# A change to a kernel

A Trainium2 kernel in Tile. Each change is traced through the code before it is run; then its result is given, and at the end why.

## The inputs

From the reference program:

~~~python
D_MODEL = 1024
BATCH = 1
SEQ = 1024
DEPTH = 2
MEM_LEN = 256
Q_BLOCK = 128
MAX_GROUPS = 8
N_BRANCHES = 4
BRANCH_WIDTH = 256
MLA_HEADS = 4
MLA_NOPE = 64
MLA_ROPE = 32
MLA_V = 64
MLA_Q_RANK = 384
MLA_KV_RANK = 256
ROPE_THETA = 10000.0
SB_HEADS = 4
SB_HEAD_DIM = 64
FOX_HEADS = 4
FOX_HEAD_DIM = 64
MEM_HEADS = 4
MEM_HEAD_DIM = 64
MERGE_RANK = 128
RMS_EPS = 1e-6
LN_EPS = 1e-5
DEEPNORM_ALPHA = (2 * DEPTH) ** 0.25
DEEPNORM_BETA = (8 * DEPTH) ** -0.25
IN_SPLITS = (
    MLA_Q_RANK,
    MLA_KV_RANK,
    MLA_ROPE,
    3 * SB_HEADS * SB_HEAD_DIM,
    3 * FOX_HEADS * FOX_HEAD_DIM,
    FOX_HEADS,
    MEM_HEADS * MEM_HEAD_DIM,
    N_BRANCHES * BRANCH_WIDTH,
    MERGE_RANK,
)
IN_WIDTH = sum(IN_SPLITS)
kernel_name = "hybrid_mla_stickbreak_fox_memory_deepnorm"
_drawn_inputs = setup_inputs
def setup_inputs(seed: int = 0) -> dict:
    key = jax.random.key(seed)
    ks = jax.random.split(key, 16)
    f32 = jnp.float32
    def nrm(k, shape, scale):
        return jax.random.normal(k, shape, f32) * scale
    x = nrm(ks[0], (BATCH, SEQ, D_MODEL), 1.0)
    mem = nrm(ks[1], (BATCH, MEM_LEN, D_MODEL), 1.0)
    offsets = jax.random.randint(ks[2], (BATCH, 1), 0, 4096, dtype=jnp.int32)
    positions = (jnp.arange(SEQ, dtype=jnp.int32)[None, :] + offsets).astype(jnp.int32)
    w_in = nrm(ks[3], (DEPTH, D_MODEL, IN_WIDTH), D_MODEL ** -0.5)
    mla_q_norm = 1.0 + nrm(ks[4], (DEPTH, MLA_Q_RANK), 0.02)
    mla_w_qb = nrm(ks[5], (DEPTH, MLA_Q_RANK, MLA_HEADS * (MLA_NOPE + MLA_ROPE)), MLA_Q_RANK ** -0.5)
    mla_kv_norm = 1.0 + nrm(ks[6], (DEPTH, MLA_KV_RANK), 0.02)
    mla_w_kvb = nrm(ks[7], (DEPTH, MLA_KV_RANK, MLA_HEADS * (MLA_NOPE + MLA_V)), MLA_KV_RANK ** -0.5)
    fox_forget_bias = jax.random.uniform(ks[8], (DEPTH, FOX_HEADS), f32, 1.0, 4.0)
    w_mem_kv = nrm(ks[9], (DEPTH, D_MODEL, 2 * MEM_HEADS * MEM_HEAD_DIM), D_MODEL ** -0.5)
    w_merge_up = nrm(ks[10], (DEPTH, MERGE_RANK, N_BRANCHES * D_MODEL), MERGE_RANK ** -0.5)
    w_branch = nrm(ks[11], (DEPTH, N_BRANCHES, BRANCH_WIDTH, D_MODEL), BRANCH_WIDTH ** -0.5 * DEEPNORM_BETA)
    w_out = nrm(ks[12], (DEPTH, D_MODEL, D_MODEL), D_MODEL ** -0.5 * DEEPNORM_BETA)
    ln_gain = 1.0 + nrm(ks[13], (DEPTH, D_MODEL), 0.02)
    ln_bias = nrm(ks[14], (DEPTH, D_MODEL), 0.02)
    return {"x": x, "mem": mem, "positions": positions, "w_in": w_in,
            "mla_q_norm": mla_q_norm, "mla_w_qb": mla_w_qb,
            "mla_kv_norm": mla_kv_norm, "mla_w_kvb": mla_w_kvb,
            "fox_forget_bias": fox_forget_bias, "w_mem_kv": w_mem_kv,
            "w_merge_up": w_merge_up, "w_branch": w_branch, "w_out": w_out,
            "ln_gain": ln_gain, "ln_bias": ln_bias}
def setup_inputs(seed=0):
    import zlib
    import numpy as np
    out = dict(_drawn_inputs(seed))
    spreads = {}
    factors = {'mem': 7.113,
     'mla_q_norm': 8.0,
     'mla_w_qb': 6.643,
     'mla_kv_norm': 8.0,
     'mla_w_kvb': 5.13,
     'fox_forget_bias': 4.014,
     'w_mem_kv': 6.679}
    for name, (base, spread) in spreads.items():
        noise = np.random.default_rng([zlib.crc32(name.encode()), seed]).standard_normal(out[name].shape)
        drawn = base * np.exp(spread * noise) if base else spread * noise
        out[name] = __import__('jax').numpy.asarray(drawn.astype(out[name].dtype))
    for name, factor in factors.items():
        out[name] = (out[name] * factor).astype(out[name].dtype)
    return out
~~~

## The kernel

This version passes the check below. Parts that the changes do not touch are left out, as marked.

~~~python
from contextlib import ExitStack
import numpy as np
import concourse.bass as bass
import concourse.tile as tile
from concourse import mybir
from concourse._compat import with_exitstack
from concourse.masks import make_identity
F32 = mybir.dt.float32
F32R = mybir.dt.float32r
I32 = mybir.dt.int32
AF = mybir.ActivationFunctionType
ALU = mybir.AluOpType
AX = mybir.AxisListType
PSUM = bass.MemoryType.PSUM
DRAM = bass.MemoryType.DRAM
P = 128
D = 1024
S = 1024
DEPTH = 2
AHEAD = 2
LAG = 2
Q_ORDER = (3, 0, 2, 1)
NB = S // P
KT = D // P
MEM = 256
QR, KVR, ROPE = 384, 256, 32
HALF = 512
BIG = float(2.0**100)
ALPHA = float((2 * DEPTH) ** 0.25)
SB0 = QR + KVR + ROPE
FOX0 = SB0 + 768
FF0 = FOX0 + 768
# ... lines 33 to 37 left out
TWO_PI = 2.0 * np.pi
ALL = slice(0, P)
def two_pi_parts():
    parts, rest = [], TWO_PI
    for bits in (8, 9, 10):
        e = int(np.floor(np.log2(rest)))
        q = 2.0 ** (e - bits + 1)
        c = np.floor(rest / q) * q
        parts.append(float(c))
        rest -= c
    parts.append(float(np.float32(rest)))
    return parts
@with_exitstack
def decoder_trunk(ctx: ExitStack, tc: tile.TileContext, x, mem, positions, w_in, mla_q_norm, mla_w_qb,
                  mla_kv_norm, mla_w_kvb, fox_forget_bias, w_mem_kv, w_merge_up, w_branch, w_out,
                  ln_gain, ln_bias, out, dump=None):
    nc = tc.nc
    act, dve, pool, pe = nc.scalar, nc.vector, nc.gpsimd, nc.tensor
    cp = ctx.enter_context(tc.tile_pool(name="cp", bufs=1))
    up = ctx.enter_context(tc.tile_pool(name="up", bufs=62))
    wp = ctx.enter_context(tc.tile_pool(name="wp", bufs=7))
    rp = ctx.enter_context(tc.tile_pool(name="rp", bufs=3))
    hp = ctx.enter_context(tc.tile_pool(name="hp", bufs=4))
    tp = ctx.enter_context(tc.tile_pool(name="tp", bufs=2))
    sp = ctx.enter_context(tc.tile_pool(name="sp", bufs=8))
    pst = ctx.enter_context(tc.tile_pool(name="pst", bufs=2, space=PSUM))
    psj = ctx.enter_context(tc.tile_pool(name="psj", bufs=4, space=PSUM))
    psy = ctx.enter_context(tc.tile_pool(name="psy", bufs=2, space=PSUM))
    dp = ctx.enter_context(tc.tile_pool(name="dp", bufs=1, space=DRAM))
    uid = [0]
    def nm(s):
        uid[0] += 1
        return f"{s}_{uid[0]}"
    def U(s, dt=F32R):
        return up.tile([P, HALF], dt, tag="U", name=nm(s))
    def W(s, w=S):
        if w <= HALF:
            return U(s, F32)[:, :w]
        return wp.tile([P, S], F32, tag="W", name=nm(s))[:, :w]
    def TMP(s="tmp"):
        return tp.tile([P, HALF], F32, tag="tmp", name=nm(s))
    def SM(s, n=1):
        return sp.tile([P, 16], F32, tag="sm", name=nm(s))[:, :n]
    def PJ(s="pj"):
        return psj.tile([P, HALF], F32, tag="pj", name=nm(s))
    def PT(s="pt"):
        return pst.tile([P, HALF], F32, tag="pt", name=nm(s))
    def PS(s="sc"):
        return psj.tile([P, HALF], F32, tag="pj", name=nm(s))
    def f(ap):
        return ap.bitcast(F32)
    table_load = [None]
    table_users = []
    def after(later, earlier):
        tc.add_manual_dep(later.ins, earlier.ins.name,
                          mybir.DependencyInfo(mybir.DependencyClass.NoSync, mybir.DependencyReason.DATA), reason="table")
    def tfn(*args, **kw):
        i = act.activation(*args, **kw)
        if table_load[0] is not None:
            after(i, table_load[0])
        table_users.append(i)
    table_name = [None]
    def table(name):
        if name == table_name[0]:
            return
        table_name[0] = name
        i = act.preload_act_table_set(name)
        for u in table_users:
            after(i, u)
        table_users.clear()
        table_load[0] = i
    def split_evac(src, h, l, scale=None):
        if scale is None:
            act.copy(h, src)
            dve.tensor_tensor(l, src, f(h), ALU.subtract)
        else:
            act.activation(h, src, AF.Copy, scale=scale)
            dve.scalar_tensor_tensor(l, src, scale, f(h), ALU.mult, ALU.subtract)
    def split_pool(src, h, l):
        pool.tensor_scalar(h, src, 1.0, 1.0, ALU.mult, ALU.mult)
        pool.tensor_tensor(l, src, f(h), ALU.subtract)
    ident = cp.tile([P, P], F32, name="ident")
    make_identity(nc, ident)
    ident_r = cp.tile([P, P], F32R, name="ident_r")
    act.copy(ident_r, ident)
    mask = cp.tile([P, S], F32, name="mask")
    pool.memset(mask, 0.0)
    pool.affine_select(mask[:, S - P:], mask[:, S - P:], [[-1, P]], ALU.is_ge, -BIG, base=0, channel_multiplier=1)
    strict = cp.tile([P, P], F32, name="strict")
    pool.memset(strict, 0.0)
    pool.affine_select(strict, strict, [[-1, P]], ALU.is_gt, -BIG, base=0, channel_multiplier=1)
    strict_r = cp.tile([P, P], F32R, name="strict_r")
    act.copy(strict_r, strict)
    ones = cp.tile([P, P], F32, name="ones")
    pool.memset(ones, 1.0)
    tri = cp.tile([P, P], F32, name="tri")
    pool.affine_select(tri, ones, [[1, P]], ALU.is_ge, 0.0, base=0, channel_multiplier=-1)
    xs = dp.tile([S, D], F32, name="xs")
    ckv_d = dp.tile([S, KVR], F32, name="ckv_d")
    cq_d = dp.tile([QR, S], F32, name="cq_d")
    y_d = dp.tile([2 * KVR, S], F32, name="y_d")
    def rsqrt(dst, m, n):
        t = SM("rs_t", n)
        tfn(t, m, AF.Ln)
        tfn(dst, t, AF.Exp, scale=-0.5)
        dve.tensor_tensor(t, dst, dst, ALU.mult)
        dve.tensor_tensor(t, t, m, ALU.mult)
        dve.tensor_scalar(t, t, -0.5, 1.5, ALU.mult, ALU.add)
        dve.tensor_tensor(dst, dst, t, ALU.mult)
    xT = {}
    def transpose_x(half, tiles):
        for k in range(KT):
            ps = PT("xtp") if k % 2 else PJ("xtp")
            for t in range(4):
                pe.transpose(ps[:, t * P:(t + 1) * P], tiles[t](k), ident)
            h, l = U("xTh"), U("xTl")
            split_evac(ps, h, l)
            xT[(k, half)] = (h, l)
            yield
    def wload(src, nk, c0, cols, queue=None):
# ... lines 158 to 160 left out
        for k0 in range(0, nk, per):
            n = min(per, nk - k0)
            raw = rp.tile([P, HALF], F32, tag="wr", name=nm("wr"))[:, :n * cols].rearrange("p (k c) -> p k c", c=cols)
            nc.sync.dma_start(raw, v[:, k0:k0 + n, c0:c0 + cols])
            wh = hp.tile([P, HALF], F32R, tag="wh", name=nm("wh"))[:, :n * cols].rearrange("p (k c) -> p k c", c=cols)
            wl = hp.tile([P, HALF], F32R, tag="wl", name=nm("wl"))[:, :n * cols].rearrange("p (k c) -> p k c", c=cols)
            split_pool(raw, wh, wl)
            for k in range(n):
                res.append((wh[:, k, :], wl[:, k, :]))
        return res
    def wload_u(src, nk, c0, cols, tag):
        res = []
        for k in range(nk):
            raw = rp.tile([P, HALF], F32, tag="wr", name=nm("wr"))[:, :cols]
            nc.sync.dma_start(raw, src[k * P:(k + 1) * P, c0:c0 + cols])
            wh, wl = U(tag + "h")[:, :cols], U(tag + "l")[:, :cols]
            split_pool(raw, wh, wl)
            res.append((wh, wl))
        return res
    def passes(ps, stat, mov, nk):
        for k in range(nk):
            (ah, al), (bh, bl) = stat[k], mov[k]
            pe.matmul(ps, ah, bh, start=k == 0, stop=False)
            pe.matmul(ps, ah, bl, start=False, stop=False)
            pe.matmul(ps, al, bh, start=False, stop=k == nk - 1)
            yield
    pending = []
    class Stream:
        def __init__(self):
            self.todo = []
            self.ready = []
            self.pieces = 0
        def add(self, src, nk, c0, cols=P):
            self.todo.append((src, nk, c0, cols))
        def pull(self):
            while self.todo and self.pieces < 2:
                src, nk, c0, cols = self.todo.pop(0)
                n = -(-nk * cols // HALF)
                self.ready.append((n, wload(src, nk, c0, cols)))
                self.pieces += n
        def get(self):
            if not self.ready:
                self.pull()
            n, r = self.ready.pop(0)
            self.pieces -= n
            self.pull()
            return r
    st = Stream()
    def xmov(half):
        return [xT[(k, half)] for k in range(KT)]
    def proj(evac):
        w = st.get()
        for half in range(2):
            ps = PJ()
            yield from passes(ps, w, xmov(half), KT)
            evac(ps, half)
    def stack_pair(dst, scale, order="hl"):
        def evac(ps, half):
            a, b = U("opA"), U("opB")
            for t, r0 in ((a, 0), (b, 64)):
                lo = 64 - r0
                act.activation(t[r0:r0 + 64, :], ps[r0:r0 + 64, :], AF.Copy, scale=scale)
                dve.scalar_tensor_tensor(t[lo:lo + 64, :], ps[r0:r0 + 64, :], scale, f(t[r0:r0 + 64, :]),
                                         ALU.mult, ALU.subtract)
            dst[0].append(a)
            dst[1].append(b)
        return evac
    def v_from_T(vT, nblk):
        v = []
        for b0 in range(0, nblk, 4):
            n = min(4, nblk - b0)
            ps = PT("vtp")
            for b in range(n):
                pe.transpose(ps[:, b * P:(b + 1) * P], vT[b0 // 4][:, b * P:(b + 1) * P], ident)
            for b in range(0, n, 2):
                t = U("v").rearrange("p (b h c) -> p b h c", b=2, h=2)
                s = ps[:, b * P:(b + 2) * P].rearrange("p (b h c) -> p b h c", b=2, h=2)
                act.copy(t[:, :, :, 0:64], s)
                dve.tensor_tensor(t[:, :, :, 64:128], s, f(t[:, :, :, 0:64]), ALU.subtract)
                v += [t[:, 0], t[:, 1]]
        return v
    def stream_qkv(base, pair):
        for i in range(3):
            st.add(w_in_l[0], KT, base + 256 * i + pair * P)
    def pair_qkv(op, scale):
        op["q"], op["k"] = ([], []), ([], [])
        yield from proj(stack_pair(op["q"], scale))
        yield from proj(stack_pair(op["k"], 1.0))
        vT = [None, None]
        def evac(ps, half):
            vT[half] = U("vT", F32)
            act.copy(vT[half], ps)
        yield from proj(evac)
        op["v"] = v_from_T(vT, NB)
        yield
    def swapped(q, head, qg):
        s2 = tp.tile([P, 256], F32R, tag="s2", name=nm("s2"), bufs=3)
        src = q[head][qg // 2][:, (qg % 2) * 256:(qg % 2) * 256 + 256]
        nc.sync.dma_start(f(s2[0:64, :]), f(src[64:128, :]))
        nc.sync.dma_start(f(s2[64:128, :]), f(src[0:64, :]))
        return s2
    class Unit:
        def __init__(self, op, head, qg, kind, aux=None):
            self.op, self.head, self.qg, self.kind, self.aux = op, head, qg, kind, aux
            self.p = []
        def prep(self):
            self.s2 = swapped(self.op["q"], self.head, self.qg)
        def qk(self, o, i, kk, c0, n, diagonal):
            op, h, qg = self.op, self.head, self.qg
            c = (qg % 2) * 256 + i * P
            sbm = self.kind == "sb" and diagonal
            mla = self.kind == "mla"
            pe.matmul(o, op["q"][h][qg // 2][:, c:c + P], kk, start=True, stop=False)
            pe.matmul(o, self.s2[:, i * P:(i + 1) * P], kk, start=False, stop=not (mla or sbm))
            if mla:
                pe.matmul(o, op["qpe"][h][qg // 2][:, c:c + P], op["kpe"][c0 // HALF][:, :n], start=False, stop=True)
            if sbm:
                pe.matmul(o[:, n - P:n], ident_r, strict_r, start=False, stop=True)
        def scores(self):
# ... lines 280 to 299 left out
            for i in range(2):
# ... lines 301 to 337 left out
                dve.reciprocal(sm, sm)
                pool.tensor_scalar(p, p, sm, 1.0, ALU.mult, ALU.mult)
                self.p.append(p)
        def chunks(self):
            if self.kind == "mem":
                return [[(0, 0, 0), (1, 1, 0)]]
            g = self.qg
            return [[(2 * j, 0, 0), (2 * j + 1, 1, 0)] for j in range(g)] + [[(2 * g, 1, 0), (2 * g + 1, 0, 1)]]
        def values(self):
            chs = self.chunks()
            for j, ch in enumerate(chs):
                pt = PT()
                lo = HALF
                for b, s, q0 in ch:
                    for i in range(q0, 2):
                        c = s * 256 + i * P
                        lo = min(lo, c)
                        pe.transpose(pt[:, c:c + P], self.p[i][:, b * P:(b + 1) * P], ident)
                ph = tp.tile([P, HALF], F32R, tag="ph", name=nm("ph"), bufs=LAG + 1)
                pl = tp.tile([P, HALF], F32R, tag="pl", name=nm("pl"), bufs=LAG + 1)
                split_evac(pt[:, lo:], ph[:, lo:], pl[:, lo:])
                yield
                products.append((self, j, len(chs), ch, ph, pl))
                if len(products) > LAG:
                    product()
                    yield
        def add_heads(self):
            y = self.y
            yt = self.op["y"][self.qg // 2]
            c = (self.qg % 2) * 256
            r0 = 64 * self.head
            t = TMP("yc")
            act.copy(t[r0:r0 + 64, :256], y[64 - r0:128 - r0, :])
            dve.tensor_tensor(yt[r0:r0 + 64, c:c + 256], y[r0:r0 + 64, :], t[r0:r0 + 64, :256], ALU.add)
    products = []
    def product():
        u, j, n_ch, ch, ph, pl = products.pop(0)
        if j == 0:
            u.y = psy.tile([P, HALF], F32, tag="y", name=nm("y"))[:, :256]
        seq = [(b, s, q0, ph) for b, s, q0 in ch] + [(b, s, q0, pl) for b, s, q0 in reversed(ch)]
        for n, (b, s, q0, src) in enumerate(seq):
            pe.matmul(u.y[:, q0 * P:256], u.op["v"][b][:, u.head, :], src[:, s * 256 + q0 * P:s * 256 + 256],
                      start=j == 0 and n == 0, stop=j == n_ch - 1 and n == len(seq) - 1)
        if j == n_ch - 1:
            u.add_heads()
    def chain(*gens):
        for g in gens:
            yield from g
    def weave(main, side, every, finish=True):
        for n, _ in enumerate(main):
            yield
            if n % every == every - 1:
                next(side, None)
        yield from side if finish else ()
    def drain(g):
        for _ in g:
            pass
    def steps(g, n):
        for _ in range(n):
            if next(g, 0) == 0:
                return
    flight = []
    def flush():
        for u in flight:
            drain(u.values())
        flight.clear()
        while products:
            product()
    def run(units, filler, total):
        order = list(units)
        gaps = sum(len(u.chunks()) * 2 + (1 if u.kind == "mem" else 2 + 2 * (u.qg // 2)) for u in units)
        done = [0, 0]
        def gap():
            done[0] += 1
            want = done[0] * total // gaps
            steps(filler, want - done[1])
            done[1] = want
        for i, u in enumerate(order):
            if i == 0:
                u.prep()
            if i + 1 < len(order):
                order[i + 1].prep()
            for _ in u.scores():
                gap()
            flight.append(u)
            if len(flight) > AHEAD:
                for _ in flight.pop(0).values():
                    gap()
        drain(filler)
    w_in_l = [None]
    def x_tiles(src, half, between=lambda q: None):
        qs = []
        v = src[half * HALF:(half + 1) * HALF, :].rearrange("(t p) c -> p t c", p=P)
        for q in range(4):
            xt = W("xn").rearrange("p (t c) -> p t c", t=4)
            nc.sync.dma_start(xt, v[:, :, q * 256:(q + 1) * 256])
            qs.append(xt)
            between(q)
        return [lambda k, t=t: qs[k // 2][:, t, (k % 2) * P:(k % 2) * P + P] for t in range(4)]
    late_x = [lambda: transpose_x(1, x_tiles(x[0], 1))]
    wA = []
    wA_raw = []
    wF = [None]
    def load_wA(layer, k0, k1):
        if k0 == 0:
            wF[0] = tp.tile([P, KT, 4], F32, tag="wF", name=nm("wF"), bufs=1)
            nc.sync.dma_start(wF[0], w_in[layer, :, FF0:FF0 + 4].rearrange("(k p) c -> p k c", p=P))
        for k in range(k0, k1):
            raw = U("wAr", F32)[:, :292]
            nc.sync.dma_start(raw[:, :288], w_in[layer, k * P:(k + 1) * P, QR:QR + 288])
            dve.tensor_copy(raw[:, 288:292], wF[0][:, k, :])
            wA_raw.append(raw)
    def split_wA():
        while wA_raw:
            raw = wA_raw.pop(0)
            wh, wl = U("wAh")[:, :292], U("wAl")[:, :292]
            act.copy(wh, raw)
            pool.tensor_tensor(wl, raw, f(wh), ALU.subtract)
            wA.append((wh, wl))
    first_x = transpose_x(0, x_tiles(x[0], 0, lambda q: load_wA(0, 2 * q, 2 * q + 2)))
    drain(weave(first_x, (split_wA() for _ in range(1)), 2))
    pos_i = cp.tile([P, NB], I32, name="pos_i")
    nc.sync.dma_start(pos_i, positions.rearrange("o (b p) -> p (o b)", p=P), allow_slow_non_contiguous=True)
    pos_f = cp.tile([P, NB], F32, name="pos_f")
    dve.tensor_copy(pos_f, pos_i)
    inv = cp.tile([P, 16], F32, name="inv")
    freqs = (10000.0 ** (-np.arange(0, ROPE, 2, dtype=np.float64) / ROPE)).astype(np.float32)
    for j in range(16):
        pool.memset(inv[:, j:j + 1], float(freqs[j]))
    cosT = cp.tile([P, NB, 16], F32, name="cosT")
    sinT = cp.tile([P, NB, 16], F32, name="sinT")
    ang = up.tile([P, NB, 16], F32, tag="U", name="ang")
    turns = up.tile([P, NB, 16], F32, tag="U", name="turns")
# ... lines 471 to 486 left out
    for layer in range(DEPTH):
        w_in_l[0] = w_in[layer]
        last_layer = layer == DEPTH - 1
        xsrc = x[0] if layer == 0 else xs
        table("natural_log_exp_and_others")
        if layer:
            load_wA(layer, 4, KT)
        split_wA()
        stream_qkv(FOX0, 0)
        st.pull()
        ckv = [U("ckv", F32).rearrange("p (b c) -> p b c", b=2) for _ in range(4)]
        kpn = tp.tile([P, NB, ROPE], F32, tag="kpn", name=nm("kpn"), bufs=1)
        fn = tp.tile([P, NB, 4], F32, tag="fn", name=nm("fn"), bufs=1)
# ... lines 500 to 513 left out
        fb = tp.tile([P, 4], F32, tag="fb", name=nm("fb"), bufs=1)
# ... lines 515 to 517 left out
        lf = tp.tile([P, NB, 4], F32, tag="lf", name=nm("lf"), bufs=1)
# ... lines 519 to 527 left out
        c_nat = tp.tile([P, NB, 4], F32, tag="cn", name=nm("cn"), bufs=1)
        pre = tp.tile([P, NB, 4], F32, tag="pre", name=nm("pre"), bufs=1)
# ... lines 530 to 542 left out
        rot = tp.tile([P, NB, ROPE], F32, tag="rot", name=nm("rot"), bufs=1)
        rt2 = tp.tile([P, NB, 16], F32, tag="rt2", name=nm("rt2"), bufs=1)
        def rope(dst, src, cs, sn, t, mul):
            x1, x2 = src[..., 0:16], src[..., 16:32]
            mul(dst[..., 0:16], x1, cs, ALU.mult)
            mul(t, x2, sn, ALU.mult)
            mul(dst[..., 0:16], dst[..., 0:16], t, ALU.subtract)
            mul(dst[..., 16:32], x1, sn, ALU.mult)
            mul(t, x2, cs, ALU.mult)
            mul(dst[..., 16:32], dst[..., 16:32], t, ALU.add)
        rope(rot, kpn, cosT, sinT, rt2, pool.tensor_tensor)
        def ckb_for(hg):
            t = W("ckb")
            for half in range(2):
                ps = PS("ckp")
                for b in range(4):
                    pe.transpose(ps[:, b * P:(b + 1) * P], c_nat[:, 4 * half + b, hg:hg + 1].broadcast_to((P, P)), ident)
                act.copy(t[:, half * HALF:(half + 1) * HALF], ps)
            return t
        def fox_units(op, pair):
            us = []
            for h in range(2):
                cell = []
                def aux(h=h, cell=cell):
                    if not cell:
                        cell.append(ckb_for(2 * pair + h))
                    return cell[0], c_nat, 2 * pair + h
                us += [Unit(op, h, g, "fox", aux) for g in Q_ORDER]
            return us
        def new_op():
            return {"y": [U("y", F32), U("y", F32)]}
        def units(op, kind):
            return [Unit(op, h, g, kind) for h in range(2) for g in Q_ORDER]
        ys = {}
# ... lines 577 to 579 left out
        def evac_mr(ps, half):
            mr[half] = U("mr", F32)
            act.copy(mr[half], ps)
        gq = tp.tile([P, 3], F32, tag="gq", name=nm("gq"), bufs=1)
        gk = tp.tile([P, 2], F32, tag="gk", name=nm("gk"), bufs=1)
# ... lines 585 to 588 left out
        def cq_proj():
            for i in range(3):
                def evac(ps, half):
                    t = U("cq", F32)
                    act.copy(t, ps)
                    cq[i][half] = t
                    if i == 0:
                        sq[half] = U("sq", F32)
                        pool.tensor_tensor(sq[half], t, t, ALU.mult)
                    else:
                        q2 = TMP("q2")
                        pool.tensor_tensor(q2, t, t, ALU.mult)
                        pool.tensor_tensor(sq[half], sq[half], q2, ALU.add)
                yield from proj(evac)
        def cq_norm():
            ss = SM("ssq", NB)
            ps = PT("ssp")
            for b in range(NB):
                pe.matmul(ps[:, 2 * b:2 * b + 1], sq[b // 4][:, (b % 4) * P:(b % 4) * P + P], ones[:, 0:1], start=True, stop=True)
            dve.tensor_scalar(ss, ps[:, 0:16].rearrange("p (b t) -> p b t", t=2)[:, :, 0], 1.0 / QR, 1e-6, ALU.mult, ALU.add)
            yield
            rq = SM("rq", NB)
            rsqrt(rq, ss, NB)
            yield
            yield
            for half in range(2):
                ps = PT("rqb")
                for b in range(4):
                    c = 4 * half + b
                    pe.transpose(ps[:, b * P:(b + 1) * P], rq[:, c:c + 1].broadcast_to((P, P)), ident)
                for i in range(3):
                    t = cq[i][half]
                    dve.scalar_tensor_tensor(t, t, gq[:, i:i + 1], ps, ALU.mult, ALU.mult)
                    nc.sync.dma_start(cq_d[i * P:(i + 1) * P, half * HALF:(half + 1) * HALF], t)
                yield
        mo = [{}, {}]
        def mem_prep():
            m2 = []
            for b in range(2):
                t = W("memn")
                nc.sync.dma_start(t, mem[0, b * P:(b + 1) * P, :])
                m2.append(t)
            memT = []
            for k0 in range(0, KT, 2):
                ps = PT("mtp")
                for k in range(2):
                    for b in range(2):
                        pe.transpose(ps[:, k * 256 + b * P:k * 256 + (b + 1) * P], m2[b][:, (k0 + k) * P:(k0 + k + 1) * P], ident)
                h, l = U("memh"), U("meml")
                split_evac(ps, h, l)
                for k in range(2):
                    memT.append((h[:, k * 256:(k + 1) * 256], l[:, k * 256:(k + 1) * 256]))
                yield
            for pair in range(2):
                w = st.get()
                ps = PJ("mk")
                yield from passes(ps[:, :MEM], w, memT, KT)
                a = U("mk")
                ks = (a[:, 0:MEM], a[:, MEM:])
                for t, r0 in zip(ks, (0, 64)):
                    lo = 64 - r0
                    act.copy(t[r0:r0 + 64, :], ps[r0:r0 + 64, :MEM])
                    dve.tensor_tensor(t[lo:lo + 64, :], ps[r0:r0 + 64, :MEM], f(t[r0:r0 + 64, :]), ALU.subtract)
                mo[pair]["k"] = ks
                w = st.get()
                ps = PJ("mv")
                yield from passes(ps[:, :MEM], w, memT, KT)
                t = TMP("mvT")
                act.copy(t[:, :MEM], ps[:, :MEM])
                mo[pair]["v"] = v_from_T([t], 2)
                yield
        gt = {}
        def gate(n, pair):
            def evac(ps, half):
                t = U("gate", F32)
                tfn(t, ps, AF.Tanh, scale=0.5)
                dve.scalar_tensor_tensor(t, t, 1.0, ps, ALU.add, ALU.mult)
                if (n, pair) in ys:
                    y = ys[(n, pair)][half]
                    pool.tensor_tensor(y, y, t, ALU.mult)
                    if n != 2:
                        r = (0 if n == 1 else KVR) + pair * P
                        nc.sync.dma_start(y_d[r:r + P, half * HALF:(half + 1) * HALF], y)
                        ys[(n, pair)][half] = None
                else:
                    gt[(n, pair, half)] = t
            yield from proj(evac)
        drain(pair_qkv(fox[0], SC64))
        stream_qkv(FOX0, 1)
        stream_qkv(SB0, 0)
        fox[0].update(new_op())
        ys[(2, 0)] = fox[0]["y"]
        run(fox_units(fox[0], 0), pair_qkv(fox[1], SC64), 49)
        fox[1].update(new_op())
        ys[(2, 1)] = fox[1]["y"]
        stream_qkv(SB0, 1)
        run(fox_units(fox[1], 1), pair_qkv(sb[0], SC64), 49)
        sb[0].update(new_op())
        ys[(1, 0)] = sb[0]["y"]
        for i in range(3):
            st.add(w_in_l[0], KT, i * P)
        st.add(w_in_l[0], KT, MR0)
        run(units(sb[0], "sb"), pair_qkv(sb[1], SC64), 49)
        sb[1].update(new_op())
        ys[(1, 1)] = sb[1]["y"]
        for pair in range(2):
            st.add(w_mem_kv[layer], KT, pair * P)
            st.add(w_mem_kv[layer], KT, 256 + pair * P)
        for pair in range(2):
            mo[pair]["q"] = ([], [])
            st.add(w_in_l[0], KT, MQ0 + pair * P)
        run(units(sb[1], "sb"), chain(cq_proj(), weave(proj(evac_mr), cq_norm(), 4)), 70)
        for n, pair in ((2, 0), (2, 1), (1, 0), (1, 1), (3, 0), (3, 1), (0, 0), (0, 1)):
            st.add(w_in_l[0], KT, GZ0 + n * 256 + pair * P)
        drain(mem_prep())
        drain(proj(stack_pair(mo[0]["q"], SC64)))
        table("exp_and_others")
        for pair in range(2):
            mo[pair].update(new_op())
        run(units(mo[0], "mem") + units(mo[1], "mem"), chain(proj(stack_pair(mo[1]["q"], SC64)), gate(2, 0), gate(2, 1), gate(1, 0), gate(1, 1)), 80)
        for pair in range(2):
            ys[(3, pair)] = mo[pair]["y"]
        flush()
        drain(chain(gate(3, 0), gate(3, 1)))
        wkv_h, wkv_l = [], []
        for k in range(2):
            raw = rp.tile([P, HALF], F32, tag="wr", name=nm("wr"))
            nc.sync.dma_start(raw, mla_w_kvb[layer, k * P:(k + 1) * P, :])
            h, l = U("wkvh"), U("wkvl")
            sv = raw.rearrange("p (h t c) -> p t h c", h=4, t=2)
            hv, lv = (t.rearrange("p (t h c) -> p t h c", t=2, h=4) for t in (h, l))
            split_pool(sv, hv, lv)
            wkv_h.append(h)
            wkv_l.append(l)
        ckvT = {}
        for half in range(2):
            cks = []
            for b in range(0, 4, 2):
                t = U("ckv", F32).rearrange("p (b c) -> p b c", b=2)
                r = (4 * half + b) * P
                nc.sync.dma_start(t, ckv_d[r:r + 2 * P, :].rearrange("(b p) c -> p b c", p=P))
                cks += [t[:, 0], t[:, 1]]
            for k in range(2):
# ... lines 732 to 734 left out
                h, l = U("ckTh"), U("ckTl")
                split_evac(ps, h, l, gk[:, k:k + 1])
                ckvT[(k, half)] = (h, l)
        del cks
        t4 = wp.tile([P, NB, 4, ROPE], F32R, tag="W", name=nm("t4"))
        rotb = rot.unsqueeze(2).broadcast_to((P, NB, 2, ROPE))
        act.copy(t4[:, :, 0:2, :], rotb)
        dve.tensor_tensor(t4[:, :, 2:4, :], rotb, f(t4[:, :, 0:2, :]), ALU.subtract)
        kpe = []
        for half in range(2):
            ps = PT("kpT")
            for b in range(4):
                pe.transpose(ps[:, b * P:(b + 1) * P], f(t4[:, 4 * half + b]).rearrange("p a c -> p (a c)"), ident)
            t = U("kpe")
            act.copy(t, ps)
            kpe.append(t)
        drain(chain(gate(0, 0), gate(0, 1)))
        xT.clear()
        ml = [{"q": ([], []), "k": ([], [])} for _ in range(2)]
        def wsl(h, l, n, c0):
            return [(h[k][:, c0:c0 + P], l[k][:, c0:c0 + P]) for k in range(n)]
        def mla_k(pair):
            for half in range(2):
                ps = PJ()
                yield from passes(ps, wsl(wkv_h, wkv_l, 2, pair * P), [ckvT[(k, half)] for k in range(2)], 2)
                stack_pair(ml[pair]["k"], 1.0)(ps, half)
        def mla_v(pair):
            vT = []
            for half in range(2):
                ps = PJ()
                yield from passes(ps, wsl(wkv_h, wkv_l, 2, 256 + pair * P), [ckvT[(k, half)] for k in range(2)], 2)
                t = U("vT", F32)
                act.copy(t, ps)
                vT.append(t)
            ml[pair]["v"] = v_from_T(vT, NB)
            yield
        qpe = [[], [], [], []]
        cqT = [[], []]
        t4s = [[], []]
        def load_cq(half):
            for k in range(3):
                t = U("cq", F32)
                nc.sync.dma_start(t, cq_d[k * P:(k + 1) * P, half * HALF:(half + 1) * HALF])
                h, l = U("cqh"), U("cql")
                split_evac(t, h, l)
                cqT[half].append((h, l))
        def mla_q(half):
            for pair in range(2):
                ps = PJ()
                yield from passes(ps, wsl(wq_h, wq_l, 3, pair * P), cqT[half], 3)
                stack_pair(ml[pair]["q"], SC96)(ps, half)
        def mla_qpe(half):
            ps = PJ("qpe")
            for b in range(4):
                toks = [tuple(t[:, b * P:(b + 1) * P] for t in cqT[half][k]) for k in range(3)]
                yield from passes(ps[:, b * P:(b + 1) * P], toks, wsl(wq_h, wq_l, 3, 256), 3)
            src = ps.rearrange("p (b h c) -> p b h c", b=4, h=4)
            qr = U("qr", F32).rearrange("p (b h c) -> p b h c", b=4, h=4)
            qt = TMP("qt")[:, :256].rearrange("p (b h c) -> p b h c", b=4, h=4)
            cs, sn = (t[:, 4 * half:4 * half + 4].unsqueeze(2).broadcast_to((P, 4, 4, 16)) for t in (cosT, sinT))
            rope(qr, src, cs, sn, qt, dve.tensor_tensor)
            pool.tensor_scalar(qr, qr, SC96, 1.0, ALU.mult, ALU.mult)
            for b2 in range(2):
                t4 = wp.tile([P, 2, 4, 4, ROPE], F32R, tag="W", name=nm("qt4"))
                for b in range(2):
                    t = t4[:, b]
                    qb_ = qr[:, 2 * b2 + b].unsqueeze(2).broadcast_to((P, 4, 2, ROPE))
                    act.copy(t[:, :, 0::2, :], qb_)
                    dve.tensor_tensor(t[:, :, 1::2, :], qb_, f(t[:, :, 0::2, :]), ALU.subtract)
                    t4s[half].append(t)
            yield
        def mla_qpT(half):
            for h in range(4):
                pt = PT("qpT")
                for b in range(4):
                    pe.transpose(pt[:, b * P:(b + 1) * P], f(t4s[half][b][:, h]).rearrange("p a c -> p (a c)"), ident)
                o = U("qpe")
                act.copy(o, pt)
                qpe[h].append(o)
            yield
        load_cq(0)
        wq_h, wq_l = [], []
        for k in range(3):
            raw = rp.tile([P, HALF], F32, tag="wr", name=nm("wr"))
            nc.sync.dma_start(raw[:, :384], mla_w_qb[layer, k * P:(k + 1) * P, :])
            h, l = U("wqh"), U("wql")
            sv = raw[:, :384].rearrange("p (h c) -> p h c", h=4)
            for c0, c1, d0 in ((0, 64, 0), (64, 96, 256)):
                n = 4 * (c1 - c0)
                hv, lv = (t[:, d0:d0 + n].rearrange("p (h c) -> p h c", h=4) for t in (h, l))
                split_pool(sv[:, :, c0:c1], hv, lv)
            wq_h.append(h)
            wq_l.append(l)
        drain(chain(mla_k(0), mla_qpe(0)))
        load_cq(1)
        drain(chain(mla_k(1), mla_q(0), mla_qpT(0), mla_qpe(1), mla_v(0), mla_q(1), mla_qpT(1), mla_v(1)))
        for pair in range(2):
            ml[pair]["kpe"] = kpe
            ml[pair]["qpe"] = [qpe[2 * pair], qpe[2 * pair + 1]]
        yb = {}
        def split_y(n):
            for pair in range(2):
                for half in range(2):
                    y = ys[(n, pair)][half]
                    if y is None:
                        y = U("y", F32)
                        r = (0 if n == 1 else KVR) + pair * P
                        nc.sync.dma_start(y, y_d[r:r + P, half * HALF:(half + 1) * HALF])
                    h, l = U("ybh"), U("ybl")
                    split_evac(y, h, l, 0.25)
                    yb[(n, pair, half)] = (h, l)
                del ys[(n, pair)]
        acc = {}
        merged = {}
        def stream_merge(n):
            for ct in range(KT):
                if ct % 2 == 0:
                    st.add(w_merge_up[layer], 1, n * D + ct * P, 2 * P)
                    st.add(w_branch[layer, n], 2, ct * P, 2 * P)
        def merge(n, first, final):
            if first:
                for half in range(2):
                    h, l = U("mrh"), U("mrl")
                    split_evac(mr[half], h, l)
                    mr[half] = (h, l)
            split_y(n)
            for ct in range(KT):
                if ct % 2 == 0:
                    wu2, wb2 = st.get(), st.get()
                wu, wb = ([tuple(t[:, (ct % 2) * P:(ct % 2) * P + P] for t in w) for w in w2] for w2 in (wu2, wb2))
                for half in range(2):
                    pg = PJ("pg")
                    drain(passes(pg, wu, [mr[half]], 1))
                    t = TMP("mg")
                    tfn(t, pg, AF.Tanh, scale=0.5)
                    yield
                    pb = PJ("pb")
                    drain(passes(pb, wb, [yb[(n, pr, half)] for pr in range(2)], 2))
                    if first:
                        acc[(ct, half)] = U("acc", F32)
                        dve.scalar_tensor_tensor(acc[(ct, half)], t, 1.0, pb, ALU.add, ALU.mult)
                    else:
                        a = acc[(ct, half)]
                        dve.scalar_tensor_tensor(t, t, 1.0, pb, ALU.add, ALU.mult)
                        dve.tensor_tensor(a, a, t, ALU.add)
                        if final:
                            h, l = U("mgh"), U("mgl")
                            split_evac(a, h, l)
                            merged[(ct, half)] = (h, l)
                            del acc[(ct, half)]
                    yield
            for pr in range(2):
                for half in range(2):
                    del yb[(n, pr, half)]
        for n in (2, 1, 3):
            stream_merge(n)
        for pair in range(2):
            ml[pair].update(new_op())
        mg = chain(merge(2, True, False), merge(1, False, False), merge(3, False, False))
        run(units(ml[0], "mla") + units(ml[1], "mla"), mg, 96)
        flush()
        stream_merge(0)
        for pair in range(2):
            for half in range(2):
                y = ml[pair]["y"][half]
                pool.tensor_tensor(y, y, gt[(0, pair, half)], ALU.mult)
            ys[(0, pair)] = ml[pair]["y"]
        gt.clear()
        drain(merge(0, False, True))
        del mr
        table("natural_log_exp_and_others")
        gb = []
        for src in (ln_gain, ln_bias):
            t = W("lnp")
            nc.sync.dma_start(t, src[layer].partition_broadcast(P))
            gb.append(t)
        stats = tp.tile([P, NB, 2, 6], F32, tag="bst", name=nm("bst"), bufs=1)
        res = {}
        nat = {}
        def ln(t):
# ... lines 915 to 923 left out
            for half, c in enumerate(cs):
                dve.scalar_tensor_tensor(o[:, c], res.pop((t, half)), mv[:, 0:1], gb[0][:, c], ALU.subtract, ALU.mult)
            for c in cs if t == NB - 1 else [slice(0, D)]:
                dve.scalar_tensor_tensor(o[:, c], o[:, c], r, gb[1][:, c], ALU.mult, ALU.add)
                nc.sync.dma_start(dst[t * P:(t + 1) * P, c], o[:, c])
            nat[t] = o
        early_x = [iter(())]
        for col in range(2):
            wo = wload_u(w_out[layer], KT, col * HALF, HALF, "wo")
            for t in range(NB):
                xr = U("xr", F32)
                nc.sync.dma_start(xr, xsrc[t * P:(t + 1) * P, col * HALF:(col + 1) * HALF])
                ps = PJ("po")
                toks = [tuple(m[:, (t % 4) * P:(t % 4) * P + P] for m in merged[(k, t // 4)]) for k in range(KT)]
                drain(weave(passes(ps, toks, wo, KT), early_x[0], 2, t == NB - 1))
                r = U("res", F32)
                dve.scalar_tensor_tensor(r, xr, ALPHA, ps, ALU.mult, ALU.add)
                dve.bn_stats(stats[:, t, col], r)
                res[(t, col)] = r
                if col:
                    ln(t)
                    if t == 4 and not last_layer:
                        early_x[0] = transpose_x(0, [lambda k, o=nat.pop(i): o[:, k * P:(k + 1) * P] for i in range(4)])
                    if t == 5 and not last_layer:
                        load_wA(layer + 1, 0, 4)
                        split_wA()
            del wo
        if not last_layer:
            late_x.append(lambda n4=[nat[i] for i in range(4, 8)]:
                          transpose_x(1, [lambda k, o=o: o[:, k * P:(k + 1) * P] for o in n4]))
        nat.clear()
        merged.clear()
_INS = ("x", "mem", "positions", "w_in", "mla_q_norm", "mla_w_qb", "mla_kv_norm", "mla_w_kvb", "fox_forget_bias",
        "w_mem_kv", "w_merge_up", "w_branch", "w_out", "ln_gain", "ln_bias")
def kernel(**inputs):
    import concourse.bacc as bacc
    from concourse.bass_utils import run_bass_kernel_spmd
    nc = bacc.Bacc("TRN2", target_bir_lowering=False, num_devices=1)
    arrays, args = {}, []
    for name in _INS:
        a = np.ascontiguousarray(inputs[name])
        arrays[f"in_{name}_dram"] = a
        args.append(nc.dram_tensor(f"in_{name}_dram", a.shape, mybir.dt.from_np(a.dtype), kind="ExternalInput").ap())
    args.append(nc.dram_tensor("out_0_dram", (1, S, D), F32, kind="ExternalOutput").ap())
    with tile.TileContext(nc, schedule_with_timeline_sim=True) as tc:
        decoder_trunk(tc, *args)
    r = run_bass_kernel_spmd(nc, [arrays], core_ids=[0])
    return r.results[0]["out_0_dram"]
~~~

## The check

Each version is built for the chip and then run in the instruction-level simulator with its race detector on. The run must end, and the outputs must be finite and agree with the reference within bounds. A version can fail by a data race, a semaphore race, a deadlock, NaN or inf, wrong values, a read of memory that it has not written, or a refusal by the build. The simulator fills memory that was never written with NaN and refuses most reads of bytes that still belong to an earlier tile. Tile gives a tile its slot at its first write; tiles of one tag take their slots in the order in which the code first writes them, while other ready work may be reordered; a deadlock over slots is found when the kernel is built.

## Change 1, to the kernel above

~~~diff
--- before.py
+++ after.py
@@ -19,6 +19,8 @@
 DEPTH = 2
 AHEAD = 2
 LAG = 2
+MG_EARLY = 14
+MG_LATE = 12
 Q_ORDER = (3, 0, 2, 1)
 NB = S // P
 KT = D // P
@@ -397,13 +399,15 @@
             if next(g, 0) == 0:
                 return
     flight = []
-    def flush():
-        for u in flight:
-            drain(u.values())
-        flight.clear()
+    def finish(filler, every):
+        while flight:
+            for _ in flight.pop(0).values():
+                steps(filler, every)
         while products:
             product()
-    def run(units, filler, total):
+            steps(filler, every)
+        drain(filler)
+    def run(units, filler, total, rest=True):
         order = list(units)
         gaps = sum(len(u.chunks()) * 2 + (1 if u.kind == "mem" else 2 + 2 * (u.qg // 2)) for u in units)
         done = [0, 0]
@@ -423,7 +427,8 @@
             if len(flight) > AHEAD:
                 for _ in flight.pop(0).values():
                     gap()
-        drain(filler)
+        if rest:
+            drain(filler)
     w_in_l = [None]
     def x_tiles(src, half, between=lambda q: None):
         qs = []
@@ -698,7 +703,7 @@
             mo[pair]["q"] = ([], [])
             st.add(w_in_l[0], KT, MQ0 + pair * P)
         run(units(sb[1], "sb"), chain(cq_proj(), weave(proj(evac_mr), cq_norm(), 4)), 70)
-        for n, pair in ((2, 0), (2, 1), (1, 0), (1, 1), (3, 0), (3, 1), (0, 0), (0, 1)):
+        for n, pair in ((2, 0), (2, 1), (1, 0), (1, 1), (0, 0), (0, 1), (3, 0), (3, 1)):
             st.add(w_in_l[0], KT, GZ0 + n * 256 + pair * P)
         drain(mem_prep())
         drain(proj(stack_pair(mo[0]["q"], SC64)))
@@ -708,8 +713,7 @@
         run(units(mo[0], "mem") + units(mo[1], "mem"), chain(proj(stack_pair(mo[1]["q"], SC64)), gate(2, 0), gate(2, 1), gate(1, 0), gate(1, 1)), 80)
         for pair in range(2):
             ys[(3, pair)] = mo[pair]["y"]
-        flush()
-        drain(chain(gate(3, 0), gate(3, 1)))
+        finish(chain(gate(0, 0), gate(0, 1)), 2)
         wkv_h, wkv_l = [], []
         for k in range(2):
             raw = rp.tile([P, HALF], F32, tag="wr", name=nm("wr"))
@@ -748,7 +752,7 @@
             t = U("kpe")
             act.copy(t, ps)
             kpe.append(t)
-        drain(chain(gate(0, 0), gate(0, 1)))
+        drain(chain(gate(3, 0), gate(3, 1)))
         xT.clear()
         ml = [{"q": ([], []), "k": ([], [])} for _ in range(2)]
         def wsl(h, l, n, c0):
@@ -812,25 +816,6 @@
                 act.copy(o, pt)
                 qpe[h].append(o)
             yield
-        load_cq(0)
-        wq_h, wq_l = [], []
-        for k in range(3):
-            raw = rp.tile([P, HALF], F32, tag="wr", name=nm("wr"))
-            nc.sync.dma_start(raw[:, :384], mla_w_qb[layer, k * P:(k + 1) * P, :])
-            h, l = U("wqh"), U("wql")
-            sv = raw[:, :384].rearrange("p (h c) -> p h c", h=4)
-            for c0, c1, d0 in ((0, 64, 0), (64, 96, 256)):
-                n = 4 * (c1 - c0)
-                hv, lv = (t[:, d0:d0 + n].rearrange("p (h c) -> p h c", h=4) for t in (h, l))
-                split_pool(sv[:, :, c0:c1], hv, lv)
-            wq_h.append(h)
-            wq_l.append(l)
-        drain(chain(mla_k(0), mla_qpe(0)))
-        load_cq(1)
-        drain(chain(mla_k(1), mla_q(0), mla_qpT(0), mla_qpe(1), mla_v(0), mla_q(1), mla_qpT(1), mla_v(1)))
-        for pair in range(2):
-            ml[pair]["kpe"] = kpe
-            ml[pair]["qpe"] = [qpe[2 * pair], qpe[2 * pair + 1]]
         yb = {}
         def split_y(n):
             for pair in range(2):
@@ -851,14 +836,17 @@
                 if ct % 2 == 0:
                     st.add(w_merge_up[layer], 1, n * D + ct * P, 2 * P)
                     st.add(w_branch[layer, n], 2, ct * P, 2 * P)
-        def merge(n, first, final):
+        def merge(n, first, final, following):
             if first:
                 for half in range(2):
                     h, l = U("mrh"), U("mrl")
                     split_evac(mr[half], h, l)
                     mr[half] = (h, l)
-            split_y(n)
+            if (n, 0, 0) not in yb:
+                split_y(n)
             for ct in range(KT):
+                if ct == KT - 2 and following is not None:
+                    split_y(following)
                 if ct % 2 == 0:
                     wu2, wb2 = st.get(), st.get()
                 wu, wb = ([tuple(t[:, (ct % 2) * P:(ct % 2) * P + P] for t in w) for w in w2] for w2 in (wu2, wb2))
@@ -888,19 +876,39 @@
                     del yb[(n, pr, half)]
         for n in (2, 1, 3):
             stream_merge(n)
+        mg = chain(merge(2, True, False, 1), merge(1, False, False, 3), merge(3, False, False, None))
+        load_cq(0)
+        wq_h, wq_l = [], []
+        for k in range(3):
+            raw = rp.tile([P, HALF], F32, tag="wr", name=nm("wr"))
+            nc.sync.dma_start(raw[:, :384], mla_w_qb[layer, k * P:(k + 1) * P, :])
+            h, l = U("wqh"), U("wql")
+            sv = raw[:, :384].rearrange("p (h c) -> p h c", h=4)
+            for c0, c1, d0 in ((0, 64, 0), (64, 96, 256)):
+                n = 4 * (c1 - c0)
+                hv, lv = (t[:, d0:d0 + n].rearrange("p (h c) -> p h c", h=4) for t in (h, l))
+                split_pool(sv[:, :, c0:c1], hv, lv)
+            wq_h.append(h)
+            wq_l.append(l)
+        drain(chain(mla_k(0), mla_qpe(0)))
+        load_cq(1)
+        drain(weave(chain(mla_k(1), mla_q(0), mla_qpT(0), mla_qpe(1), mla_v(0), mla_q(1), mla_qpT(1), mla_v(1)),
+                    mg, 3, False))
+        for pair in range(2):
+            ml[pair]["kpe"] = kpe
+            ml[pair]["qpe"] = [qpe[2 * pair], qpe[2 * pair + 1]]
         for pair in range(2):
             ml[pair].update(new_op())
-        mg = chain(merge(2, True, False), merge(1, False, False), merge(3, False, False))
-        run(units(ml[0], "mla") + units(ml[1], "mla"), mg, 96)
-        flush()
+        run(units(ml[0], "mla") + units(ml[1], "mla"), mg, 96 - MG_EARLY - MG_LATE, False)
         stream_merge(0)
+        finish(mg, 1)
         for pair in range(2):
             for half in range(2):
                 y = ml[pair]["y"][half]
                 pool.tensor_tensor(y, y, gt[(0, pair, half)], ALU.mult)
             ys[(0, pair)] = ml[pair]["y"]
         gt.clear()
-        drain(merge(0, False, True))
+        drain(merge(0, False, True, None))
         del mr
         table("natural_log_exp_and_others")
         gb = []
~~~

### Trace

1. The hunks in order.
- New constants `MG_EARLY = 14`, `MG_LATE = 12`.
- `flush()` becomes `finish(filler, every)`, which interleaves leftover value work with a filler. It touches tags `pt`, `ph`, `pl`, `y` and `tmp`, plus the filler's own tags.
- `run` gains `rest`; with False the filler is left unfinished.
- The gate weight stream order becomes 2,1,0,3, touching `wr`, `wh`, `wl`.
- `gate(0,*)` moves into the memory finish, and `gate(3,*)` moves after `kpe`. Both use tags `U` and `pj`.
- The MLA preparation block moves below `merge`.
- `merge` gains `following`, with an early `split_y`, touching `U`.
- `mg` (tags `U`, `pj`, `tmp`, `wr`, `wh`, `wl`) is created earlier and woven, one step per three, into the MLA preparation.
- `stream_merge(0)` now precedes `finish(mg, 1)`. The last merge passes `None`.

2. Does the stream order match its consumers? The adds are (2,\*), (1,\*), (0,\*), (3,\*). Consumption is gates 2 and 1 in the run, 0 in `finish`, and 3 after `kpe`. They agree. The merge adds go 2, 1, 3, then 0 appended behind. `get` pops in that order, and a late append cannot overtake.

3. Is every y complete before its gate? `gate(3, …)` multiplies `ys[(3, pair)]` after `finish`, which empties `flight` and `products`, so `add_heads` has been issued. `gate(0, …)` finds no `(0, pair)` in `ys` and stores `gt`, so it reads no unfinished y. Closed by `if (n, pair) in ys`.

4. Are the activation tables right? Every moved Tanh stays between `table("exp_and_others")` and the later `table("natural_log_exp_and_others")`. The Trainium skill's ScalarE page lists tanh in the exp set. `tfn` keeps the edges to the load.

5. Does `split_y(following)` read finished data? For n=1 and n=3, `y` is None and is loaded from `y_d`, which the gates wrote by DMA before. Tile tracks the dependency through the DRAM tile. For `following=3`, `gate(3)` has been drained before `mg` first steps. The guard `(n, 0, 0) not in yb` avoids a second split.

6. Does tag `U` (62 slots) hold at `kpe`? Lifetimes run from first write to last access. `mo` and the older `op` tiles stay named in Python but have no more accesses. Counting them as live would already overflow the passing version: 32 `xT` + 4 `ys2` + 2 `mr` + 4 wkv + 8 `ckvT` + 2 `kpe` + 12 tiles of `mo` = 64. So last access is the measure.
The new count: `xT` 16 pairs = 32, `ys2` 4, `ys3` 4, `gt` 4, `mr` 2, wkv 4, `ckvT` 8, `kpe` 2 = 60. One gate tile makes 61. During the second `ckvT` half the sum reaches 60 with two `ckv` tiles. It fits.

7. What is live in `U` before the weave? `gate(3)` takes the `n != 2` branch, so its y tiles go to `y_d` and are free. Live:
- `gt` 4, `ys2` 4, `mr` 2
- wkv 4, `ckvT` 8, `kpe` 2
- cqT[0] 6, cqT[1] 6, wq 6
- k of pair 0: 4

That is 46.

8. At which yields does `mg` step? `passes` yields once per k. `mla_k(1)` is n=0..3, `mla_q(0)` n=4..9, `mla_qpT(0)` n=10, `mla_qpe(1)` n=11..22 plus 23, `mla_v(0)` n=24..27 plus 28, `mla_q(1)` n=29..34. `mg` steps follow n = 2, 5, 8, 11, 14, 17, 20, 23, 26, 29. Odd steps end after a Tanh; even steps first-write one `acc` tile. Step 1 also makes mrh/mrl and `split_y(2)`.

9. Running count in `U`:
- k pair 1, first half: 48.
- Step 1: mrh/mrl +4, `mr` −2; yb +8, `ys2` −4: 54.
- k pair 1, second half: 56.
- Step 2 (n=5): acc, 57.
- q half 0, pair 0: 59. Pair 1's matmuls end cqT[0] (−6): 53; its two tiles: 55.
- `mla_qpT(0)`: 4 `qpe`, 59.
- Step 4 (n=11): 60. Step 6 (n=17): 61.
- `qr` in `mla_qpe(1)`: 62, then released: 61.
- Step 8 (n=23): fourth acc, 62.
- `mla_v(0)`, after n=25: `t = U("vT", F32)` is the 63rd.

10. Check of the 62, name by name: `gt` 4, mrh/mrl 4, yb 8, wkv 4, `ckvT` 8, `kpe` 2, cqT[1] 6, wq 6, k 8, q half 0 4, `qpe` half 0 4, acc 4. The sum is 62.

11. Can reordering free one of these without the 63rd tile?
- wkv and `ckvT` end in `mla_v(1)`.
- cqT[1] and wq end in the second pair of `mla_q(1)`.
- k, q, `qpe` and `kpe` end in the attention run, and `gt` after it.
- yb, mrh/mrl and acc end in merge work that must first-write more acc tiles.

The earliest candidate is cqT[1], whose last readers are matmuls that write only PSUM. They may run ahead if tag `pj` (4 slots) lets them.

12. `pj` after step 8, in first-write order: v half 0 (n=24) is held, since its evacuation `act.copy(t, ps)` needs the 63rd `U` tile. v half 1 (n=26) is held for the same reason. The `pg` of step 9 is released by Tanh into `tmp`. q half 1 pair 0 (n=29) is held, because `stack_pair` needs `opA`, which comes later in `U` order. The `pb` of step 10 is held by the write to the fifth acc, also later in `U` order. That is four held. The pair 1 tile of `mla_q(1)` (n=32) is the next first write and has no slot, so cqT[1] and wq are never released. `mla_v(1)` lies later still in `pj`.

13. Can another tag relieve this? `PT` serves `v_from_T`, which reads the unwritten vT. `products` is empty and no scores of this phase have started. The cycle closes: vT waits for a `U` slot, the nearest release waits for a `pj` slot, and all `pj` holders wait for `U` tiles at or after vT. An earlier overfull point would have been q half 0, and there the matmuls of pair 1 could run ahead; here they cannot. Step 6 of `mg` needs only its own acc and fits.

14. Remaining places. `wh`/`wl` in merge hold current and next wu/wb, four slots, and the old pair is released before its replacement. PSUM `y` order in `finish` is unchanged. Lines left out (parts of kernel, scores, wload) do not decide this: any live `U` tile in them would only raise the count.

15. Weighing: data order, tables and streams close. The slot cycle in `U` and `pj` during the weave arises in layer 0 on every schedule that keeps first-write order, though it exceeds the limit by a single tile. The forecast is a slot deadlock found when the kernel is built.

Verdict before the run: it deadlocks (chance of passing: 10 in 100).

### Result

The version deadlocked.

~~~text
DeadlockException: Deadlock detected!
Tile wh_1508_6540 (needed by I-6542, InstTensorScalarPtr from kernel.py::119) is waiting for a slot of tag 'wh' of pool 'hp' (bufs=4); all of that tag's slots are held by wh_1378_6049, wh_1381_6055, wh_1424_6259, wh_1427_6265.
Tile wr_1580_6756 (needed by I-6757, InstDMACopy from kernel.py::166) is waiting for a slot of tag 'wr' of pool 'rp' (bufs=3); all of that tag's slots are held by wr_1507_6538, wr_1510_6544, wr_1577_6750.
Tile vT_1421_6251 (needed by I-6252, InstTensorCopy from kernel.py::771) is waiting for a slot of tag 'U' of pool 'up' (bufs=62); all of that tag's slots are held by acc_1389_6088, acc_1407_6160, acc_1411_6193, acc_1419_6242, ckTh_1285_5668, ckTh_1288_5677, ckTh_1293_5690, ckTh_1296_5699, ckTl_1286_5669, ckTl_1289_5678, ckTl_1294_5691, ckTl_1297_5700, cqh_1347_5978, cqh_1350_5984, cqh_1353_5990, cql_1348_5979, cql_1351_5985, cql_1354_5991, gate_1261_5540, gate_1265_5576, gate_1273_5616, gate_1275_5644, kpe_1300_5711, kpe_1302_5718, mrh_1359_6011, mrh_1361_6015, mrl_1360_6012, mrl_1362_6016, op [cut]
Tile pj_1443_6327 (needed by I-6328, InstMatmult from kernel.py::185) is waiting for a slot of tag 'pj' of pool 'psj' (bufs=4); all of that tag's slots are held by pb_1439_6306, pj_1420_6244, pj_1422_6253, pj_1438_6302.
If the tiles on a line above must be live at the same time, raise bufs= for their tag or give some of them another tag.
  line 976, in kernel: with tile.TileContext(nc, schedule_with_timeline_sim=True) as tc:
~~~

## Trying a fix

Trace steps 9 to 12 found it: vT_1421_6251 is the 63rd tile of tag 'U', and pj_1443_6327 waits behind pb_1439_6306, pj_1420_6244, pj_1422_6253 and pj_1438_6302. The message cuts the 'U' holders. Step 14 misses a second excess: merge(2)'s early split_y(1), whose 16 yb tiles overfill the run.

~~~diff
--- before.py
+++ after.py
@@ -139,4 +139,5 @@
     cq_d = dp.tile([QR, S], F32, name="cq_d")
     y_d = dp.tile([2 * KVR, S], F32, name="y_d")
+    g_d = dp.tile([KVR, S], F32, name="g_d")
     def rsqrt(dst, m, n):
         t = SM("rs_t", n)
@@ -663,5 +664,4 @@
                 mo[pair]["v"] = v_from_T([t], 2)
                 yield
-        gt = {}
         def gate(n, pair):
             def evac(ps, half):
@@ -677,5 +677,5 @@
                         ys[(n, pair)][half] = None
                 else:
-                    gt[(n, pair, half)] = t
+                    nc.sync.dma_start(g_d[pair * P:(pair + 1) * P, half * HALF:(half + 1) * HALF], t)
             yield from proj(evac)
         drain(pair_qkv(fox[0], SC64))
@@ -877,5 +877,5 @@
         for n in (2, 1, 3):
             stream_merge(n)
-        mg = chain(merge(2, True, False, 1), merge(1, False, False, 3), merge(3, False, False, None))
+        mg = chain(merge(2, True, False, None), merge(1, False, False, 3), merge(3, False, False, None))
         load_cq(0)
         wq_h, wq_l = [], []
@@ -893,5 +893,5 @@
         drain(chain(mla_k(0), mla_qpe(0)))
         load_cq(1)
-        drain(weave(chain(mla_k(1), mla_q(0), mla_qpT(0), mla_qpe(1), mla_v(0), mla_q(1), mla_qpT(1), mla_v(1)),
+        drain(weave(chain(mla_k(1), mla_v(0), mla_v(1), mla_q(0), mla_qpT(0), mla_qpe(1), mla_q(1), mla_qpT(1)),
                     mg, 3, False))
         for pair in range(2):
@@ -906,7 +906,8 @@
             for half in range(2):
                 y = ml[pair]["y"][half]
-                pool.tensor_tensor(y, y, gt[(0, pair, half)], ALU.mult)
+                g = U("gate", F32)
+                nc.sync.dma_start(g, g_d[pair * P:(pair + 1) * P, half * HALF:(half + 1) * HALF])
+                pool.tensor_tensor(y, y, g, ALU.mult)
             ys[(0, pair)] = ml[pair]["y"]
-        gt.clear()
         drain(merge(0, False, True, None))
         del mr
~~~

Parking the four gate tiles in g_d starts the weave at 42. With both mla_v calls first, its peak is about 60, and it ends at 52 with six acc tiles. Without split_y(1) during merge(2), the run peaks near 62, about where the passing version peaked. The early split_y(3) adds eight tiles after pair 0 is released. The main risk is that thin margin, with the scores lines left out; the g_d traffic is ordered like that of y_d. Chance of passing: 72 in 100.

The patched version passed the check.

The passing run bears out the three changes together: gates parked in `g_d`, both `mla_v` calls moved first, and no early `split_y(1)`; it was not run on a chip. For the check this cures the fault. It gives up that early split. No run tested that hunk alone, so "overfill the run" is an unproven estimate, as is the peak "near 62", since the `scores` lines are left out.

## Why change 1 failed

The rule, from the message and the stated slot rule: tiles of one tag take slots in the order of first writes. A tile past the limit must be able to wait for a release that needs neither that tile itself, nor a later tile of its tag, nor a slot of another tag whose holders all wait for one of these.

Before the change, `mg` first stepped inside the attention run. By then the `wkv`, `ckvT`, `cqT` and `wq` tiles had seen their last use, so in code order the merge tiles were never live in tag `U` together with them.

On a chip. The build stops while the instructions are being ordered, so no program exists and nothing reaches a chip.

The trace in hindsight. The trace reached the real cause. Steps 9 to 12 decided it: the count of 62, `vT` as the 63rd, and the four held `pj` tiles.

Step 13 is false in "An earlier overfull point would have been q half 0": the count there is 59, inside 62. The verdict did not rest on it.

The build of the failing version stopped before the data-order answers of steps 2 to 5 could be run. The patched version keeps the stream order, the gate order and the table placement, and it passed, which agrees with steps 2 to 4. For step 5 it bears out the early `split_y(3)`, but not the early `split_y(1)`, which it drops.

To carry over. When a side generator is woven into a phase that builds long-lived tiles, count the live tiles of the shared tag at each interleaved first write, and check whether the products that would release some still find a free PSUM slot.
